# Finer-grained tail of the last layer norm: half-tile residual adds, with scaling and shifting spread over three engines

A Trainium2 kernel in raw Bass, reviewed for correctness before it was run.

## The reference

~~~python
import math
import jax, jax.numpy as jnp
from jax import lax
import numpy as np
D_MODEL = 1024
BATCH = 1
SEQ = 1024
DEPTH = 1
HEAD_DIM = 64
DSA_HEADS = 8
IDX_HEADS = 8
IDX_DIM = 64
TOPK_MAX = 256
SWA_HEADS = 8
SWA_KV_HEADS = 2
WINDOW = 128
BLOCK = 128
MEM_TOKENS = 256
MEM_HEADS = 4
MEM_HEAD_DIM = D_MODEL // MEM_HEADS
D_MIX = (DSA_HEADS + SWA_HEADS) * HEAD_DIM
D_FF = 4 * D_MODEL
ROPE_THETA = 10000.0
LN_EPS = 1e-5
DEEPNORM_ALPHA = (2.0 * DEPTH) ** 0.25
DEEPNORM_BETA = (8.0 * DEPTH) ** -0.25
IN_SIZES = (DSA_HEADS * HEAD_DIM, HEAD_DIM, HEAD_DIM,
            IDX_HEADS * IDX_DIM, IDX_DIM, IDX_HEADS,
            SWA_HEADS * HEAD_DIM, SWA_KV_HEADS * HEAD_DIM, SWA_KV_HEADS * HEAD_DIM)
IN_COLS = sum(IN_SIZES)
kernel_name = "hymba_dsa_swa_sink_deepnorm_layer"
def layer_norm(x, g, b):
    xf = x.astype(jnp.float32)
    mu = jnp.mean(xf, axis=-1, keepdims=True)
    var = jnp.mean(jnp.square(xf - mu), axis=-1, keepdims=True)
    y = (xf - mu) * lax.rsqrt(var + LN_EPS)
    return (y * g.astype(jnp.float32) + b.astype(jnp.float32)).astype(x.dtype)
def rope_tables(positions, dim):
    inv = ROPE_THETA ** (-jnp.arange(0, dim, 2, dtype=jnp.float32) / dim)
    ang = positions.astype(jnp.float32)[..., None] * inv
    return jnp.cos(ang), jnp.sin(ang)
def apply_rope(x, cos, sin):
    half = x.shape[-1] // 2
    xf = x.astype(jnp.float32)
    x1, x2 = xf[..., :half], xf[..., half:]
    c, s = cos[:, :, None, :], sin[:, :, None, :]
    return jnp.concatenate([x1 * c - x2 * s, x2 * c + x1 * s], axis=-1).astype(x.dtype)
def dsa_sparse_attention(q, k, v, iq, ik, iw):
    B, S, H, dh = q.shape
    n_sel = min(TOPK_MAX, S // 4)
    nb = S // BLOCK
    key_pos = jnp.arange(S)
    scale = HEAD_DIM ** -0.5
    idx_scale = (IDX_DIM ** -0.5) * (IDX_HEADS ** -0.5)
    def to_blocks(a):
        return jnp.moveaxis(a.reshape((B, nb, BLOCK) + a.shape[2:]), 1, 0)
    def one_block(args):
        qb, iqb, iwb, start = args
        qpos = start + jnp.arange(BLOCK)
        causal = key_pos[None, :] <= qpos[:, None]
        rel = jax.nn.relu(jnp.einsum('bthd,bsd->bths', iqb, ik).astype(jnp.float32))
        score = jnp.einsum('bths,bth->bts', rel, iwb.astype(jnp.float32)) * idx_scale
        score = jnp.where(causal[None], score, -jnp.inf)
        _, sel = lax.top_k(score, n_sel)
        valid = sel <= qpos[None, :, None]
        k_sel = jax.vmap(lambda kb, ib: kb[ib])(k, sel)
        v_sel = jax.vmap(lambda vb, ib: vb[ib])(v, sel)
        logits = jnp.einsum('bthd,btnd->bthn', qb, k_sel).astype(jnp.float32) * scale
        logits = jnp.where(valid[:, :, None, :], logits, -jnp.inf)
        p = jax.nn.softmax(logits, axis=-1).astype(v.dtype)
        return jnp.einsum('bthn,btnd->bthd', p, v_sel)
    starts = jnp.arange(nb) * BLOCK
    out = lax.map(one_block, (to_blocks(q), to_blocks(iq), to_blocks(iw), starts))
    return jnp.moveaxis(out, 0, 1).reshape(B, S, H * dh)
def swa_sink_attention(q, k, v, sinks):
    B, S, Hq, dh = q.shape
    Hkv = k.shape[2]
    G = Hq // Hkv
    nb = S // BLOCK
    scale = dh ** -0.5
    qb = q.reshape(B, nb, BLOCK, Hkv, G, dh)
    def band(a):
        ab = a.reshape(B, nb, BLOCK, Hkv, dh)
        prev = jnp.pad(ab, ((0, 0), (1, 0), (0, 0), (0, 0), (0, 0)))[:, :-1]
        return jnp.concatenate([prev, ab], axis=2)
    kb, vb = band(k), band(v)
    qpos = jnp.arange(BLOCK)[:, None] + BLOCK
    kpos = jnp.arange(2 * BLOCK)[None, :]
    diff = qpos - kpos
    inband = (diff >= 0) & (diff < WINDOW)
    first = (jnp.arange(nb)[:, None, None] == 0) & (kpos[None] < BLOCK)
    valid = inband[None] & jnp.logical_not(first)
    logits = jnp.einsum('bnqhgd,bnkhd->bnhgqk', qb, kb).astype(jnp.float32) * scale
    logits = jnp.where(valid[None, :, None, None], logits, -jnp.inf)
    sink = jnp.broadcast_to(sinks.astype(jnp.float32).reshape(1, 1, Hkv, G, 1, 1),
                            logits.shape[:-1] + (1,))
    p = jax.nn.softmax(jnp.concatenate([logits, sink], axis=-1), axis=-1)[..., :-1]
    out = jnp.einsum('bnhgqk,bnkhd->bnqhgd', p.astype(v.dtype), vb)
    return out.reshape(B, S, Hq * dh)
def memory_cross_attention(x, mem, wq, wk, wv, wo):
    B, S, _ = x.shape
    M = mem.shape[1]
    q = (x @ wq).reshape(B, S, MEM_HEADS, MEM_HEAD_DIM)
    k = (mem @ wk).reshape(B, M, MEM_HEADS, MEM_HEAD_DIM)
    v = (mem @ wv).reshape(B, M, MEM_HEADS, MEM_HEAD_DIM)
    logits = jnp.einsum('bshd,bmhd->bhsm', q, k).astype(jnp.float32) * (MEM_HEAD_DIM ** -0.5)
    p = jax.nn.softmax(logits, axis=-1).astype(v.dtype)
    o = jnp.einsum('bhsm,bmhd->bshd', p, v).reshape(B, S, MEM_HEADS * MEM_HEAD_DIM)
    return o @ wo
def squared_relu_mlp(x, w_up, w_down):
    return jnp.square(jax.nn.relu(x @ w_up)) @ w_down
def setup_inputs(seed: int = 0) -> dict:
    key = jax.random.key(seed)
    ks = jax.random.split(key, 20)
    f32 = jnp.float32
    n = lambda k, shape, s: jax.random.normal(k, shape, f32) * s
    x = n(ks[0], (BATCH, SEQ, D_MODEL), 1.0)
    mem = n(ks[1], (BATCH, MEM_TOKENS, D_MODEL), 1.0)
    positions = jnp.broadcast_to(jnp.arange(SEQ, dtype=jnp.int32)[None, :], (BATCH, SEQ))
    return {
        "x": x,
        "mem": mem,
        "positions": positions,
        "w_in": n(ks[2], (DEPTH, D_MODEL, IN_COLS), D_MODEL ** -0.5),
        "b_in": n(ks[3], (DEPTH, IN_COLS), 0.01),
        "swa_sinks": n(ks[4], (DEPTH, SWA_HEADS), 0.5),
        "w_o": n(ks[5], (DEPTH, D_MIX, D_MODEL), D_MIX ** -0.5 * DEEPNORM_BETA),
        "ln1_g": 1.0 + n(ks[6], (DEPTH, D_MODEL), 0.02),
        "ln1_b": n(ks[7], (DEPTH, D_MODEL), 0.02),
        "wq_mem": n(ks[8], (DEPTH, D_MODEL, D_MODEL), D_MODEL ** -0.5),
        "wk_mem": n(ks[9], (DEPTH, D_MODEL, D_MODEL), D_MODEL ** -0.5),
        "wv_mem": n(ks[10], (DEPTH, D_MODEL, D_MODEL), D_MODEL ** -0.5),
        "wo_mem": n(ks[11], (DEPTH, D_MODEL, D_MODEL), D_MODEL ** -0.5 * DEEPNORM_BETA),
        "ln2_g": 1.0 + n(ks[12], (DEPTH, D_MODEL), 0.02),
        "ln2_b": n(ks[13], (DEPTH, D_MODEL), 0.02),
        "w_up": n(ks[14], (DEPTH, D_MODEL, D_FF), D_MODEL ** -0.5 * DEEPNORM_BETA),
        "w_down": n(ks[15], (DEPTH, D_FF, D_MODEL), D_FF ** -0.5 * DEEPNORM_BETA),
        "ln3_g": 1.0 + n(ks[16], (DEPTH, D_MODEL), 0.02),
        "ln3_b": n(ks[17], (DEPTH, D_MODEL), 0.02),
    }
def reference(x, mem, positions, w_in, b_in, swa_sinks, w_o, ln1_g, ln1_b,
              wq_mem, wk_mem, wv_mem, wo_mem, ln2_g, ln2_b,
              w_up, w_down, ln3_g, ln3_b):
    B, S, _ = x.shape
    cos, sin = rope_tables(positions, HEAD_DIM)
    offsets = np.cumsum(IN_SIZES)[:-1].tolist()
    h = x
    for l in range(DEPTH):
        proj = h @ w_in[l] + b_in[l]
        dq, dk, dv, iq, ik, iw, sq, sk, sv = jnp.split(proj, offsets, axis=-1)
        dq = apply_rope(dq.reshape(B, S, DSA_HEADS, HEAD_DIM), cos, sin)
        dk = apply_rope(dk.reshape(B, S, 1, HEAD_DIM), cos, sin)[:, :, 0]
        iq = apply_rope(iq.reshape(B, S, IDX_HEADS, IDX_DIM), cos, sin)
        ik = apply_rope(ik.reshape(B, S, 1, IDX_DIM), cos, sin)[:, :, 0]
        o_dsa = dsa_sparse_attention(dq, dk, dv, iq, ik, iw)
        sq = apply_rope(sq.reshape(B, S, SWA_HEADS, HEAD_DIM), cos, sin)
        sk = apply_rope(sk.reshape(B, S, SWA_KV_HEADS, HEAD_DIM), cos, sin)
        sv = sv.reshape(B, S, SWA_KV_HEADS, HEAD_DIM)
        o_swa = swa_sink_attention(sq, sk, sv, swa_sinks[l])
        mix = jnp.concatenate([o_dsa, o_swa], axis=-1) @ w_o[l]
        h = layer_norm(DEEPNORM_ALPHA * h + mix, ln1_g[l], ln1_b[l])
        c = memory_cross_attention(h, mem, wq_mem[l], wk_mem[l], wv_mem[l], wo_mem[l])
        h = layer_norm(DEEPNORM_ALPHA * h + c, ln2_g[l], ln2_b[l])
        m = squared_relu_mlp(h, w_up[l], w_down[l])
        h = layer_norm(DEEPNORM_ALPHA * h + m, ln3_g[l], ln3_b[l])
    return h
_drawn_inputs = setup_inputs
def setup_inputs(seed=0):
    import zlib
    import numpy as np
    out = dict(_drawn_inputs(seed))
    spreads = {}
    factors = {'b_in': 8.0,
     'swa_sinks': 8.0,
     'ln1_g': 2.723,
     'ln1_b': 2.851,
     'ln2_g': 7.972,
     'ln2_b': 7.419,
     'ln3_g': 8.168,
     'ln3_b': 8.213}
    for name, (base, spread) in spreads.items():
        noise = np.random.default_rng([zlib.crc32(name.encode()), seed]).standard_normal(out[name].shape)
        drawn = base * np.exp(spread * noise) if base else spread * noise
        out[name] = __import__('jax').numpy.asarray(drawn.astype(out[name].dtype))
    for name, factor in factors.items():
        out[name] = (out[name] * factor).astype(out[name].dtype)
    return out
~~~

## The kernel before

This version passed the check below.

Parts that the change does not touch are left out, as marked.

~~~python
import numpy as np
import concourse.bass as bass
from concourse import mybir
from concourse.alu_op_type import AluOpType as ALU
from contextlib import ExitStack
F32 = mybir.dt.float32
F32R = mybir.dt.float32r
I32 = mybir.dt.int32
U8 = mybir.dt.uint8
U16 = mybir.dt.uint16
BF16 = mybir.dt.bfloat16
ACT = mybir.ActivationFunctionType
AX = mybir.AxisListType
P = 128
SEQ = 1024
D = 1024
FF = 4096
HEAD = 64
HEADS = 8
MEM = 256
MEM_HEADS = 4
MEM_HEAD = D // MEM_HEADS
TOPK = 256
NT = SEQ // P
NK = D // P
HALF = 512
ALPHA = 2.0 ** 0.25
LN_EPS = 1e-5
SCALE = HEAD ** -0.5
MEM_SCALE = MEM_HEAD ** -0.5
IDX_SCALE = (HEAD ** -0.5) * (HEADS ** -0.5)
MASKED = -1.0e30
FIRST_TOPK_TILE = TOPK // P
V_COLS = HEADS + HEAD + 2 * HEAD
CHUNK = 2048
PIECES = 4
C_V, C_K, C_IQ, C_SQ, C_DQ = 0, 1, 2, 4, 6
C_MEM = 8
C_MIX = C_MEM + 4 * MEM_HEADS
C_G = C_MIX + 4
C_U = C_G + 4
C_MLP = C_U + 4
N_FF = FF // 256
N_PAIRS = N_FF // 2 - 1
C_LAST = C_MLP + N_FF
UNITS = [(f, hf) for f in range(N_FF - 2) for hf in range(2)]
N_SINGLE = len(UNITS)
UNITS += [(f, hf) for hf in range(2) for f in (N_FF - 2, N_FF - 1)]
TWO_PI = 2.0 * np.pi
PI_A = 6.28125
PI_B = float(np.float32(np.round((TWO_PI - PI_A) * 2 ** 20) / 2 ** 20))
PI_C = float(np.float32(TWO_PI - PI_A - PI_B))
ROUND = 1.5 * 2.0 ** 23
PI_DOWN = float(np.nextafter(np.float32(np.pi), np.float32(0)))
# ... lines 55 to 61 left out
ROPE = rope_units()
N_HALVES = 2 * len(ROPE)
N_ROPE_INDEX = 2 + 4
N_ROPE_SWA = N_ROPE_INDEX + 4
INDEX_HALVES = {10: 2, 12: 3, 14: 7, 15: 6, 16: 5, 17: 4}
INDEX_TILES = list(INDEX_HALVES.values())
INDEX_START = {v: HEADS * j for j, v in enumerate(INDEX_HALVES)}
N_INDEX_FIRST = 2
BESIDE_HALF = max(INDEX_HALVES) + 1
WIDE_HALF = BESIDE_HALF
POOL_SPLIT = 6
ROT_IN_PSUM = range(max(INDEX_HALVES) // 2 + 1, len(ROPE) - 1)
ROT = HEAD // 2
BIAS_COLUMN = {("k", 0): 0}
# ... lines 76 to 79 left out
HEAD_ROW = {"keys": 0, "iq": 2 * P, "D": 6 * P, "S": 10 * P}
IDX = [(i, h) for i in INDEX_TILES for h in range(HEADS)]
# ... lines 82 to 89 left out
PAIR = 2
N_BAND = NT + FIRST_TOPK_TILE
BAND_HEADS = [(t, h) for t in range(N_BAND) for h in range(0, HEADS, PAIR)]
NS = len(BAND_HEADS)
PAIRS = HEADS // PAIR
DSA = [(i, h) for i in range(FIRST_TOPK_TILE, NT) for h in range(HEADS)]
ND = len(DSA)
BAND = 2 * P
# ... lines 98 to 103 left out
A_ROPE = 0
A_MEM = A_ROPE + N_HALVES
A_ATT = A_MEM + 10 * MEM_HEADS
A_UP = A_ATT + NT - FIRST_TOPK_TILE
L_ATT = 0
L_GEMM = L_ATT + ND
L_DOWN = L_GEMM + 3 * 2 * NT
T_SWA = 0
T_DSA = []
# ... lines 113 to 116 left out
T_O = _n
T_STAGE = T_O + 2 * NT
N_SEL = NT - FIRST_TOPK_TILE
WIDE = N_SEL - 3
EARLY = WIDE - 1
TOP_BIT = 30
SIGN_BIT = -(1 << 31)
N_EARLY = N_HALVES - WIDE_HALF
LAST_EARLY_BIT = TOP_BIT - N_EARLY + 1
EARLY_TILES = list(range(N_SEL - 1, EARLY - 1, -1))
WIDE_TILES = list(range(N_SEL - 1, WIDE - 1, -1))
COUNTS = [(c, TOP_BIT - j) for j in range(N_EARLY) for c in EARLY_TILES]
N_EARLY_COUNTS = len(COUNTS)
COUNTS += [(c, k) for k in range(LAST_EARLY_BIT - 1, -1, -1) for c in WIDE_TILES]
BEFORE = [max((p for p in range(q) if COUNTS[p][0] == COUNTS[q][0]), default=None) for q in range(len(COUNTS))]
COUNT_FROM, COUNT_TO = 3, 32
# ... lines 133 to 143 left out
NARROW_EARLY, BUDGET_BAND, BUDGET_DSA = 0.9, 1.8, 2.0
FIRST_PRODUCT = 2
# ... lines 146 to 153 left out
PRODUCTS = product_steps()
# ... lines 155 to 169 left out
LAST_USE = last_uses()
N_GEMM = 3 * 2 * NT
SEVEN = (6, 3, 5, 4, 1, 2, 7)
HIDDEN = {1: ((0, 0), (1, 1), ALU.add), 2: ((1, 0), (1, 1), ALU.add), 3: ((0, 0),), 4: ((1, 1),),
          5: ((0, 0), (0, 1), ALU.add), 6: ((1, 0), (0, 0), ALU.subtract), 7: ((0, 1), (1, 1), ALU.subtract)}
DOWN = {1: ((0, 0), (1, 1), ALU.add), 2: ((0, 0),), 3: ((0, 1), (1, 1), ALU.subtract),
        4: ((1, 0), (0, 0), ALU.subtract), 5: ((1, 1),), 6: ((0, 0), (0, 1), ALU.add), 7: ((1, 0), (1, 1), ALU.add)}
RESULT = {1: ((0, 0, 1), (1, 1, 1)), 2: ((1, 0, 1), (1, 1, -1)), 3: ((0, 1, 1), (1, 1, 1)),
          4: ((0, 0, 1), (1, 0, 1)), 5: ((0, 0, -1), (0, 1, 1)), 6: ((1, 1, 1),), 7: ((0, 0, 1),)}
N_SEVEN = 7 * N_PAIRS
# ... lines 180 to 188 left out
def build_layer(nc, a):
# ... lines 190 to 193 left out
    with ctx:
        def sem(name):
            return ctx.enter_context(nc.semaphore(name))
# ... lines 197 to 272 left out
                  for hf in range(2) for j in range(2)}
        relu_buf = [place(f"relu_buf{s}", [P, HALF], F32, 200.5 + 2 * s) for s in range(2)]
        ident = place("ident", [P, P], F32, 204.5)
        swa_mask = place("swa_mask", [P, 2 * P], F32, 205.5)
        causal = place("causal", [P, 2 * P], F32, 206.5)
        bias_qk = place("bias_qk", [P, 14], F32, 207.5)
        sinks = place("sinks", [P, HEADS], F32, 207.5625)
        neg_sinks = place("neg_sinks", [P, HEADS], F32, 207.59375)
        inv_freq = place("inv_freq", [P, 1], F32, 207.625)
        eps = place("eps", [P, 1], F32, 207.65625)
        bn = [place(f"bn{s}", [P, 2, 6], F32, 205.5 + s / 16) for s in range(2)]
        mean_var = [place(f"mean_var{s}", [P, 2], F32, 205.625 + s / 32) for s in range(2)]
        std = [place(f"std{s}", [P, 1], F32, 205.6875 + s / 32) for s in range(2)]
        var_eps = place("var_eps", [P, 1], F32, 205.75)
        rstd0 = place("rstd0", [P, 1], F32, 205.78125)
        newton = place("newton", [P, 1], F32, 205.8125)
        newton2 = place("newton2", [P, 1], F32, 205.84375)
        rstd = place("rstd", [P, 1], F32, 205.875)
        mem_max = [place(f"mem_max{s}", [P, 2], F32, 205.90625 + s / 32) for s in range(2)]
        mem_bias = [place(f"mem_bias{s}", [P, 2], F32, 205.96875 + s / 32) for s in range(2)]
        mem_sum = [place(f"mem_sum{s}", [P, 2], F32, 206.03125 + s / 32) for s in range(2)]
        mem_inv = place("mem_inv", [P, 2], F32, 206.09375)
        banks = ctx.enter_context(nc.psum_tensor("banks", [P, 8 * HALF], F32))
        ring_a = [banks[:, s * HALF:(s + 1) * HALF] for s in range(2)]
        ring_l = [banks[:, (1 + s) * 2 * HALF:(2 + s) * 2 * HALF] for s in range(2)]
        ring_t = [banks[:, (6 + s) * HALF:(7 + s) * HALF] for s in range(2)]
        ring_i = [banks[:, (1 + s) * 2 * HALF:(2 + s) * 2 * HALF] for s in range(3)]
        v_bank = [banks[:, s * HALF:(s + 1) * HALF] for s in range(8)]
        i_full, i_free = sems("i_full", 3), sems("i_free", 3)
        l_full, l_free = sems("l_full", 2), sems("l_free", 2)
        t_full, t_free = sems("t_full", 2), sems("t_free", 2)
        a_full, a_free = sems("a_full", 2), sems("a_free", 2)
        def freed(eng, sem2, n):
            if n >= 2:
                eng.wait_ge(sem2[n % 2], n // 2)
        def filled(eng, sem2, n):
            eng.wait_ge(sem2[n % 2], n // 2 + 1)
        def emptied(eng, sem2, n):
            eng.wait_ge(sem2[n % 2], n // 2 + 1)
        def chunk_used(eng, c):
# ... lines 313 to 372 left out
        swa_scored = sem("swa_scored")
        swa_masked = sem("swa_masked")
        swa_multiplied = sem("swa_multiplied")
        swa_free = sem("swa_free")
        sink_sum = sem("sink_sum")
        sink_done = sem("sink_done")
        hi_done = sem("hi_done")
        x_res_in = sems("x_res_in", 2)
        gb_in = sem("gb_in")
        bn_done = sem("bn_done")
        std_done = sem("std_done")
        ln_done = sem("ln_done")
        mem_bias_done = sem("mem_bias_done")
        mem_prob_done = sem("mem_prob_done")
        sq_done = sem("sq_done")
        hid_hi_done = sem("hid_hi_done")
        hid_ready = sem("hid_ready")
        out_done = sem("out_done")
        raw_up_in = sem("raw_up_in")
        seven_step = sem("seven_step")
        seven_ready = sem("seven_ready")
        hidden_summed = sem("hidden_summed")
        hidden_rounded = sem("hidden_rounded")
        hidden_ready = sem("hidden_ready")
        seven_full = sem("seven_full")
        seven_added = sem("seven_added")
        qk_dram = nc.dram_tensor("qk_dram", [2, 14 * P, SEQ], F32, kind="Internal").ap()
        g_dram = nc.dram_tensor("g_dram", [NK, P, D], F32, kind="Internal").ap()
        u_dram = nc.dram_tensor("u_dram", [NK, P, D], F32, kind="Internal").ap()
        CONSTS = [("ident", ident), ("swa_mask", swa_mask), ("causal", causal),
                  ("bias_qk", bias_qk)]
        N_CONSTS = len(CONSTS) + 2
        def roped_split(eng, r, h):
            if r < POOL_SPLIT:
                eng.wait_ge(q_split, 2 * r + h + 1)
            else:
                eng.wait_ge(q_split_late, 2 * (r - POOL_SPLIT) + h + 1)
# ... lines 410 to 437 left out
        def _(sp):
            def load_gb(n):
                sp.dma_start(gamma[:], a["gamma"][n].partition_broadcast(P)).then_inc(gb_in, 16)
                sp.dma_start(beta[:], a["beta"][n].partition_broadcast(P)).then_inc(gb_in, 16)
            def load_queries(j):
                if j < NT - FIRST_TOPK_TILE:
# ... lines 444 to 491 left out
            for c in range(2, C_MLP + 2):
# ... lines 493 to 523 left out
                if c == C_U + 1:
                    sp.wait_ge(ln_done, NT)
                    load_gb(1)
                if c == 2:
# ... lines 528 to 541 left out
                if f < 2:
                    sp.wait_ge(w_ready, PIECES * (C_MLP + f))
                else:
                    sp.wait_ge(seven_ready, number(f // 2 - 1, (2, 7)[f % 2]) + 1)
                sp.dma_start(raw[f % 2][:], a["w_down"][f]).then_inc(raw_in[f % 2], 16)
            load_down(0)
            load_down(1)
            load_up(2)
            load_up(3)
            for p in range(1, N_PAIRS):
                load_up(2 * p + 2)
                load_down(2 * p)
                load_down(2 * p + 1)
                load_up(2 * p + 3)
            load_down(N_FF - 2)
            load_down(N_FF - 1)
            sp.wait_ge(hidden_ready, 2 * N_SEVEN)
            load_gb(2)
            for t in range(NT):
                sp.wait_ge(ln_done, 2 * NT + t + 1)
                sp.dma_start(a["out"][t], h_buf[:, t, :]).then_inc(out_done, 16)
            sp.wait_ge(out_done, 16 * NT)
        @block.gpsimd
        def _(pool):
            def split_roped(r):
                for h in range(2):
                    pool.wait_ge(q_rounded, 2 * r + h + 1)
                    pool.tensor_tensor(roped[r % 2][h][:].bitcast(F32R), roped[r % 2][h][:],
                                       q_hi[h][:].bitcast(F32), ALU.subtract).then_inc(q_split_late, 1)
            split_before = {C_DQ: (6, 7), C_DQ + 1: (8, 9), C_MEM: (10, 11), C_MEM + 1: (12,), C_MEM + 2: (13,)}
            def split_weights(c, s, n, source):
                for p in range(PIECES):
                    col = slice(p * n // PIECES, (p + 1) * n // PIECES)
                    pool.tensor_scalar(w_hi[s][:, col], source[:, col], 1.0, 1.0, ALU.mult, ALU.mult)\
                        .then_inc(w_rounded, 1)
                for p in range(PIECES):
                    col = slice(p * n // PIECES, (p + 1) * n // PIECES)
                    pool.wait_ge(w_rounded, PIECES * (c - 1) + p + 1)
                    pool.tensor_tensor(w_lo[s][:, col], source[:, col], w_hi[s][:, col].bitcast(F32),
                                       ALU.subtract).then_inc(w_ready, 1)
            for c in range(1, C_MLP + 2):
                s, n = slot_of(c), columns_of(c)
                for r in split_before.get(c, ()):
                    split_roped(r)
                pool.wait_ge(raw_in[c % 2], 16 * (c // 2 + 1))
                if 2 <= c < C_MIX + 2:
                    chunk_used(pool, c - 2)
# ... lines 589 to 593 left out
            steps = [0]
            def chain(ins):
                steps[0] += 1
                ins.then_inc(seven_step, 1)
                pool.wait_ge(seven_step, steps[0])
            def split_up(f):
                pool.wait_ge(raw_up_in, 16 * (f - 1))
                chunk_used(pool, C_MLP + f - 2)
                split_weights(C_MLP + f, f % 2, CHUNK, raw_up)
            def form_weights(p, m):
# ... lines 604 to 607 left out
                for j in range(2):
                    pool.wait_ge(raw_in[j], 16 * ((C_MLP + 2) // 2 + 1 + p))
                if x < 2:
                    chunk_used(pool, C_MLP - 2)
# ... lines 612 to 620 left out
                if p:
                    form_weights(p - 1, 2)
                    form_weights(p - 1, 7)
                    split_up(2 * p + 2)
                form_weights(p, 6)
                form_weights(p, 3)
                if not p:
                    split_up(2)
                form_weights(p, 5)
                form_weights(p, 4)
                split_up(2 * p + 3)
                form_weights(p, 1)
            form_weights(N_PAIRS - 1, 2)
            form_weights(N_PAIRS - 1, 7)
            for j in range(2):
                pool.wait_ge(raw_in[j], 16 * ((C_MLP + 2) // 2 + 1 + N_PAIRS))
                multiplied_seven(pool, N_SEVEN - 1)
                split_weights(C_LAST + j, 2 + j, CHUNK, raw[j])
        @block.tensor
        def _(pe):
            def exact(dst, parts, first=True, final=True):
                for n, (lh, ll, rh, rl) in enumerate(parts):
                    pe.matmul(dst, lh, rh, start=(first and n == 0), stop=False)
                    pe.matmul(dst, lh, rl, start=False, stop=False)
                    last = pe.matmul(dst, ll, rh, start=False, stop=(final and n == len(parts) - 1))
                return last
            def parts_of(c, k):
                s, n = slot_of(c), columns_of(c)
                return [w[s][:, 0:n].rearrange("p (k n) -> p k n", k=k) for w in (w_hi, w_lo)]
            wh, wl = parts_of(C_V, NK)
            for k in range(NK):
                if k % 2 == 0:
                    pe.wait_ge(v_w_ready, k // 2 + 1)
                pe.wait_ge(x_lo_done, k + 1)
                for t in range(NT):
                    tok = slice(t * P, (t + 1) * P)
                    mm = exact(v_bank[t][:, 0:V_COLS], [(x_hi[:, k, tok], x_lo[:, k, tok], wh[:, k, :], wl[:, k, :])],
                               first=(k == 0), final=(k == NK - 1))
                    if k == NK - 1:
                        mm.then_inc(v_full, 1)
            def project(r, j):
                c, _, hf = ROPE[r]
# ... lines 663 to 670 left out
                for k in range(NK):
                    mm = exact(ring_a[n % 2][:], [(wh[:, k, col], wl[:, k, col], x_hi[:, k, tok], x_lo[:, k, tok])],
                               first=(k == 0), final=(k == NK - 1))
                    if k == NK - 1:
                        mm.then_inc(a_full[n % 2], 1)
                    elif n == N_HALVES - 1 and k == NK // 2 - 1:
                        mm.then_inc(x_lo_used, 1)
                    if n in INDEX_START:
                        index_scores(INDEX_START[n] + k)
# ... lines 680 to 700 left out
            def memory_product(use):
# ... lines 702 to 724 left out
                else:
# ... lines 726 to 730 left out
                    mm = exact(dst[:], [(kv_hi[1][:, k, row], kv_lo[1][:, k, row], wh[:, k, col], wl[:, k, col])
                                        for k in range(2)])
                mm.then_inc(a_full[m % 2], 1)
            def swa_scores(g):
                t, h = BAND_HEADS[g]
# ... lines 736 to 747 left out
                for e in range(PAIR):
                    mm = split_scores(ring_s[g % 3][:, e * BAND:(e + 1) * BAND], q_tile[j % 3][:, h + e, :],
                                      key, k0 * P, nk * P)
                mm.then_inc(swa_scored, 1)
            def swa_turn(g):
                nk = keys_of(BAND_HEADS[g][0])[1]
# ... lines 754 to 756 left out
                for b in range(PAIR * nk):
                    e, j = divmod(b, nk)
                    mm = pe.transpose(ring_t[m % 2][:, b * P:(b + 1) * P],
                                      band_prob[g % 4][:, e * BAND + j * P:e * BAND + (j + 1) * P], ident[:])
                mm.then_inc(t_full[m % 2], 1)
            def swa_values(g):
                t, h = BAND_HEADS[g]
# ... lines 764 to 768 left out
                for b in range(PAIR * nk):
                    e, j = divmod(b, nk)
                    mm = pe.matmul(swa_out[:, (h + e) * HEAD:(h + e + 1) * HEAD],
                                   band_prob_t[g % 4][:, b * P:(b + 1) * P],
                                   v_all[:, k0 + j, v0:v0 + HEAD], start=(j == 0), stop=(j == nk - 1))
                mm.then_inc(swa_multiplied, 1)
            def scores(d):
                i, h = DSA[d]
# ... lines 777 to 783 left out
                if nk * P > HALF:
                    normalised(pe, N_BAND - 1)
                split_scores(ring_l[m % 2], q_tile[j % 3][:, h, :], 0, 0, nk * P).then_inc(l_full[m % 2], 1)
            def turn_probs(d):
                nk = DSA[d][0] + 1
                pe.wait_ge(prob_done, NS + d + 1)
                for g in range((nk + 3) // 4):
                    m = T_DSA[d] + g
                    freed(pe, t_free, m)
                    for j in range(4 * g, min(4 * g + 4, nk)):
                        mm = pe.transpose(ring_t[m % 2][:, (j % 4) * P:(j % 4 + 1) * P],
                                          prob[d % 2][:, j * P:(j + 1) * P], ident[:])
                    mm.then_inc(t_full[m % 2], 1)
            def times_values(d):
                i, h = DSA[d]
# ... lines 799 to 803 left out
                for j in range(i + 1):
                    mm = pe.matmul(ring_a[m % 2][:, h * HEAD:(h + 1) * HEAD], prob_t[d % 2][:, j * P:(j + 1) * P],
                                   v_all[:, j, HEADS:HEADS + HEAD], start=(j == 0), stop=(j == i))
                mm.then_inc(a_full[m % 2] if h == HEADS - 1 else pv_done, 1)
            def turn_tile(n, block_of):
                for g in range(2):
                    freed(pe, t_free, n + g)
                    for j in range(4):
                        mm = pe.transpose(ring_t[(n + g) % 2][:, j * P:(j + 1) * P],
                                          block_of(4 * g + j), ident[:])
                    mm.then_inc(t_full[(n + g) % 2], 1)
            def turn_o(t):
                normalised(pe, t)
                normalised(pe, NT + t)
                turn_tile(T_O + 2 * t, lambda k: h_buf[:, t, k * P:(k + 1) * P])
            def turn_result(stage, t):
# ... lines 820 to 824 left out
                else:
                    pe.wait_ge(ln_done, (stage // 2) * NT + t + 1)
                    turn_tile(n, lambda k: h_buf[:, t, k * P:(k + 1) * P])
            def act_split(stage, t):
# ... lines 829 to 831 left out
            def product(g):
# ... lines 833 to 838 left out
                for kh in range(2):
                    wh, wl = parts_of(c + kh, 4)
                    mm = exact(ring_l[n % 2][:, 0:HALF],
                               [(act_hi[:, t, 4 * kh + k, :], act_lo[:, t, 4 * kh + k, :],
                                 wh[:, k, :], wl[:, k, :]) for k in range(4)],
                               first=(kh == 0), final=(kh == 1))
                mm.then_inc(l_full[n % 2], 1)
            def up(u, j):
                f, hf = UNITS[u]
# ... lines 848 to 878 left out
            def down_pair(u):
                parts = []
                for v in (u, u + 1):
                    j = UNITS[v][0] % 2
                    parts.append((hid_hi[v % 2], hid_lo[v % 2]) +
                                 tuple(w[2 + j][:].rearrange("p (k n) -> p k n", k=2) for w in (w_hi, w_lo)))
                    pe.wait_ge(w_ready, PIECES * (C_LAST + j))
                pe.wait_ge(hid_ready, 2 * (u - N_SINGLE) + 2)
                pe.wait_ge(seven_added, 4 * N_SEVEN)
                for tt in range(4):
                    n = L_DOWN + 4 * ((u - N_SINGLE) // 2) + tt
                    freed(pe, l_free, n)
                    tok = slice(tt * P, (tt + 1) * P)
                    for half in range(2):
                        col = slice(half * HALF, (half + 1) * HALF)
                        for v, (hh, hl, wh, wl) in enumerate(parts):
                            if tt == 0 and half == 0 and v == 1:
                                pe.wait_ge(hid_ready, 2 * (u - N_SINGLE) + 4)
                            mm = exact(ring_l[n % 2][:, col],
                                       [(hh[:, j, tok], hl[:, j, tok], wh[:, j, col], wl[:, j, col])
                                        for j in range(2)], first=(v == 0), final=(v == 1))
                    mm.then_inc(l_full[n % 2], 1)
            project_pairs(0, len(ROPE))
            for n in range(NS + ND + 3):
                if n < NS:
                    swa_scores(n)
                elif n < NS + ND:
                    scores(n - NS)
                uses = products_at(n)
                for use in uses[0:1]:
                    memory_product(use)
                if 0 <= n - 3 < NS:
                    swa_turn(n - 3)
                if 0 <= n - 2 - NS < ND:
                    turn_probs(n - 2 - NS)
                for use in uses[1:2]:
                    memory_product(use)
                if 0 <= n - 4 < NS:
                    swa_values(n - 4)
                if 0 <= n - 3 - NS:
# ... lines 919 to 957 left out
        def _(act):
            act.wait_ge(raw_in[0], 16)
            for p in range(PIECES):
                col = v_piece(p)
                act.activation(w_hi[0][:, col], raw[0][:, col], ACT.Copy).then_inc(v_w_rounded, 1)
            for k in range(NK):
                act.wait_ge(x_in[k], 16)
                act.activation(x_hi[:, k, :], x_raw[k][:], ACT.Copy).then_inc(x_hi_done, 1)
            act.wait_ge(trig_steps, 1)
            act.activation(sin[:], angle[:], ACT.Sin).then_inc(trig_done, 1)
# ... lines 968 to 970 left out
            def round_roped(r, h):
                act.wait_ge(rope_done, 2 * r + h + 1)
                if r >= 1:
                    act.wait_ge(qk_stored[(r - 1) % 2], 64 * ((r - 1) // 2 + 1))
                    roped_split(act, r - 1, h)
                act.activation(q_hi[h][:], roped[r % 2][h][:], ACT.Copy).then_inc(q_rounded, 1)
            def store_roped(r, part, h):
                _, what, hf = ROPE[r]
# ... lines 979 to 1018 left out
            def round_mem():
                act.wait_ge(mem_in, 16)
                act.wait_ge(x_lo_used, 1)
                act.activation(mem_hi[:], mem_raw[:], ACT.Copy).then_inc(mem_hi_done, 1)
            for r in range(len(ROPE)):
                for v in (2 * r, 2 * r + 1):
# ... lines 1025 to 1034 left out
            def move_memory(use):
# ... lines 1036 to 1043 left out
                if what < 2:
                    if h:
                        filled(act, a_full, m - 10 + 4)
                    act.activation(kv_hi[what][:], ring_a[m % 2][:], ACT.Copy).then_inc(kv_hi_done, 1)
                    return
                e = 8 * h + what - 2
# ... lines 1050 to 1147 left out
            def root(n):
                act.wait_ge(bn_done, n + 1)
                act.activation(std[n % 2][:], mean_var[n % 2][:, 1:2], ACT.Sqrt, bias=eps[:])\
                    .then_inc(std_done, 1)
            normalised(act, 2 * NT - 1)
            load_x(0)
# ... lines 1154 to 1156 left out
            for g in range(N_GEMM):
                stage, ch, t = g // (2 * NT), g // NT % 2, g % NT
                if stage == 1:
# ... lines 1160 to 1164 left out
                    for hh in range(2):
                        col = slice(hh * MEM, (hh + 1) * MEM)
                        e = act.activation(dst[:, col], ring_l[n % 2][:, col], ACT.Exp, scale=MEM_SCALE,
                                           bias=mem_bias[g % 2][:, hh:hh + 1],
                                           accum_out=mem_sum[g % 2][:, hh:hh + 1])
                    e.then_inc(l_free[n % 2], 1)
                if g + 2 < NT:
                    round_groups(T_O + 2 * (g + 2), g + 2)
# ... lines 1173 to 1179 left out
            def rectify(q):
                filled(act, a_full, A_UP + q)
                if q >= 2 * N_SINGLE + 2:
                    act.wait_ge(hid_ready, q - 2 * N_SINGLE - 1)
                act.activation(relu_buf[q % 2][:], ring_a[(A_UP + q) % 2][:], ACT.Relu)\
                    .then_inc(a_free[(A_UP + q) % 2], 1)
# ... lines 1186 to 1189 left out
            def rectify_up(p, hf, odd, j):
# ... lines 1191 to 1195 left out
                elif odd and j == 0:
                    act.wait_ge(ln_done, 2 * NT)
                act.activation(hidden[hf, odd][:, j, :], ring_a[n % 2][:], ACT.Relu).then_inc(a_free[n % 2], 1)
            def round_seventh(p, m, halves=range(2)):
# ... lines 1200 to 1203 left out
                for j in halves:
                    source = hidden_sum[x % 2][:, j, :]
                    if len(HIDDEN[m]) == 1:
                        hf, odd = HIDDEN[m][0]
                        act.wait_ge(sq_done, 2 * (4 * p + 2 * odd + hf) + j + 1)
                        source = hidden[hf, odd][:, j, :]
                    act.activation(hid_hi[x % 2][:, j, :], source, ACT.Copy).then_inc(hidden_rounded, 1)
            for j in range(2):
                rectify_up(0, 0, 0, j)
# ... lines 1213 to 1236 left out
            for q in (2 * N_SINGLE, 2 * N_SINGLE + 1):
                round_hidden(q)
            for q in (2 * N_SINGLE + 2, 2 * N_SINGLE + 3):
                rectify(q)
                round_hidden(q)
            u = N_SINGLE + 2
            for q in (2 * u, 2 * u + 1):
                rectify(q)
            for t in range(4):
                root(2 * NT + t)
            for q in (2 * u, 2 * u + 1):
                filled(act, l_full, L_DOWN + 3)
                round_hidden(q)
            for q in (2 * u + 2, 2 * u + 3):
                rectify(q)
                round_hidden(q)
            for t in range(4, NT):
                root(2 * NT + t)
        @block.vector
        def _(dve):
            steps = [0]
            def chain(ins):
                steps[0] += 1
                ins.then_inc(dve_step, 1)
                dve.wait_ge(dve_step, steps[0])
            def then(ins):
                steps[0] += 1
                ins.then_inc(dve_step, 1)
                return steps[0]
            def split_v_weights(p):
                col = v_piece(p)
                dve.wait_ge(v_w_rounded, p + 1)
                dve.tensor_tensor(w_lo[0][:, col], raw[0][:, col], w_hi[0][:, col].bitcast(F32), ALU.subtract)\
                    .then_inc(v_w_ready, 1)
            def split_x(k):
                dve.wait_ge(x_hi_done, k + 1)
                dve.tensor_tensor(x_lo[:, k, :], x_raw[k][:], x_hi[:, k, :].bitcast(F32), ALU.subtract)\
# ... lines 1274 to 1289 left out
            chain(dve.scalar_tensor_tensor(out=angle[:], in0=turns[:], scalar=-PI_C, in1=angle[:],
                                           op0=ALU.mult, op1=ALU.add))
            dve.tensor_scalar(angle[:], angle[:], PI_DOWN, -PI_DOWN, ALU.min, ALU.max).then_inc(trig_steps, 1)
            dve.wait_ge(trig_steps, 1)
            chain(dve.tensor_scalar(turns[:], angle[:], -1.0, None, ALU.mult))
# ... lines 1295 to 1320 left out
            def rope_second(r):
# ... lines 1322 to 1330 left out
                c1 = then(dve.scalar_tensor_tensor(out=turned, in0=src, scalar=b, in1=sin[:, tok],
                                                   op0=ALU.add, op1=ALU.mult))
                dve.wait_ge(dve_step, c1)
                emptied(dve, a_free, n - 1)
                dve.tensor_tensor(roped[s][0][:], roped[s][0][:], turned, ALU.subtract)\
# ... lines 1336 to 1391 left out
            def tally(c, compare, limit, start):
                if len(written) >= 2:
                    dve.wait_ge(dve_step, written[-2])
                i = FIRST_TOPK_TILE + c
                width = (i + 1) * P
# ... lines 1397 to 1681 left out
            for g in range(N_GEMM + 2):
# ... lines 1683 to 1687 left out
                if stage == 0:
                    dve.wait_ge(x_res_in[g % 2], 16 * (g // 2 + 1))
                    dve.scalar_tensor_tensor(out=h_buf[:, t, col], in0=x_res[g % 2][:], scalar=ALPHA,
                                             in1=ring_l[n % 2][:, 0:HALF], op0=ALU.mult, op1=ALU.add)\
                        .then_inc(l_free[n % 2], 1)
                elif stage == 1:
                    if g >= 2 * NT + 2:
# ... lines 1695 to 1700 left out
                elif stage == 2:
                    dve.wait_ge(ln_done, t + 1)
                    dve.scalar_tensor_tensor(out=h_buf[:, t, col], in0=h_buf[:, t, col], scalar=ALPHA,
                                             in1=ring_l[n % 2][:, 0:HALF], op0=ALU.mult, op1=ALU.add)\
                        .then_inc(l_free[n % 2], 1)
                if stage in (0, 2) and ch == 1:
                    emptied(dve, l_free, n)
# ... lines 1708 to 1724 left out
            def split_hidden(q):
                dve.wait_ge(hid_hi_done, q - 2 * N_SINGLE + 1)
                dve.tensor_tensor(hid_lo[q // 2 % 2][:, q % 2, :], relu_buf[q % 2][:],
                                  hid_hi[q // 2 % 2][:, q % 2, :].bitcast(F32), ALU.subtract)\
# ... lines 1729 to 1733 left out
            def sum_hidden(p, m):
                x = number(p, m)
                first, second, op = HIDDEN[m]
                dve.wait_ge(sq_done, max(2 * (4 * p + 2 * odd + hf) + 2 for hf, odd in (first, second)))
                multiplied_seven(dve, x - 2)
                dve.tensor_tensor(hidden_sum[x % 2][:], hidden[first][:], hidden[second][:], op)\
                    .then_inc(hidden_summed, 1)
            def low_hidden(p, m, halves=range(2)):
                x = number(p, m)
                for j in halves:
# ... lines 1744 to 1747 left out
                    dve.tensor_tensor(hid_lo[x % 2][:, j, :], source, hid_hi[x % 2][:, j, :].bitcast(F32),
                                      ALU.subtract).then_inc(hidden_ready, 1)
            def add_seventh(p, m, tiles=range(4)):
                x = number(p, m)
                for tt in tiles:
                    g = 4 * x + tt
                    dve.wait_ge(seven_full, g + 1)
                    for hf, ch, way in RESULT[m]:
                        out = h_buf[:, 4 * hf + tt, ch * HALF:(ch + 1) * HALF]
                        y = last_writer(x, hf, ch)
                        if y is None:
                            dve.wait_ge(ln_done, NT + 4 * hf + tt + 1)
                            ins = dve.scalar_tensor_tensor(out=out, in0=out, scalar=ALPHA, in1=ring_m[g % 6][:],
                                                           op0=ALU.mult, op1=ALU.add if way > 0 else ALU.subtract)
                        else:
                            dve.wait_ge(seven_added, 4 * y + tt + 1)
                            ins = dve.tensor_tensor(out, out, ring_m[g % 6][:], ALU.add if way > 0 else ALU.subtract)
                    ins.then_inc(seven_added, 1)
            for p in range(N_PAIRS):
                square_up(p, 0, 0, 0)
# ... lines 1768 to 1809 left out
                square(q)
            low_hidden(p, 7)
            add_seventh(p, 2)
            add_seventh(p, 7)
            for q in (2 * N_SINGLE, 2 * N_SINGLE + 1):
                split_hidden(q)
            def add_down(n, t):
                filled(dve, l_full, n)
                dve.wait_ge(seven_added, 4 * N_SEVEN)
                dve.tensor_tensor(h_buf[:, t, :], h_buf[:, t, :], ring_l[n % 2][:], ALU.add)\
                    .then_inc(l_free[n % 2], 1)
            for u in (N_SINGLE, N_SINGLE + 2):
                for q in (2 * u + 2, 2 * u + 3):
                    square(q)
                    split_hidden(q)
                if u == N_SINGLE:
                    for q in (2 * u + 4, 2 * u + 5):
                        square(q)
                for tt in range(4):
                    t = 2 * (u - N_SINGLE) + tt
                    n = L_DOWN + t
                    add_down(n, t)
                    emptied(dve, l_free, n)
                    moments(2 * NT + t, t)
                    if u == N_SINGLE and tt == 3:
                        for q in (2 * u + 4, 2 * u + 5):
                            split_hidden(q)
                    if t:
                        norm(2 * NT + t - 1, t - 1)
            norm(3 * NT - 1, NT - 1)
INPUTS = ("x", "x_t", "mem_t", "positions", "w_v", "w_k", "w_iq", "w_dq", "w_sq", "bias_qk", "bias_v", "sinks",
          "wk_mem", "wv_mem", "wq_mem", "wo_mem", "w_o", "w_up", "w_down", "gamma", "beta",
          "ident", "swa_mask", "causal", "inv_freq")
def k_tiles(w):
    return np.ascontiguousarray(w.reshape(-1, P, w.shape[1]).transpose(1, 0, 2))
def lay_out(x, mem, positions, w_in, b_in, swa_sinks, w_o, ln1_g, ln1_b, wq_mem, wk_mem, wv_mem, wo_mem,
            ln2_g, ln2_b, w_up, w_down, ln3_g, ln3_b):
    g = {}
    g["x"] = x[0].reshape(NT, P, D)
    g["x_t"] = x[0].T.reshape(NK, P, SEQ)
    g["mem_t"] = k_tiles(mem[0].T)
    g["positions"] = positions[0]
    at = np.cumsum([0, HEADS * HEAD, HEAD, HEAD, HEADS * HEAD, HEAD, HEADS, HEADS * HEAD, 2 * HEAD, 2 * HEAD])
    w, b = w_in[0], b_in[0]
    names = ("dq", "dk", "dv", "iq", "ik", "iw", "sq", "sk", "sv")
    part = {n: (w[:, at[i]:at[i + 1]], b[at[i]:at[i + 1]]) for i, n in enumerate(names)}
    g["w_v"] = k_tiles(np.concatenate([part[n][0] for n in ("iw", "dv", "sv")], axis=1)).reshape(P, -1)
    g["bias_v"] = np.concatenate([part[n][1] for n in ("iw", "dv", "sv")])
# ... lines 1858 to 1883 left out
    g["inv_freq"] = np.tile(inv, P // (HEAD // 2)).reshape(P, 1)
    return {n: np.ascontiguousarray(g[n]) for n in INPUTS}
def kernel(**inputs):
# ... lines 1887 to 1890 left out
    for name, array in lay_out(**{n: np.asarray(v) for n, v in inputs.items()}).items():
        arrays[f"{name}_dram"] = array
        aps[name] = nc.dram_tensor(f"{name}_dram", array.shape, mybir.dt.from_np(array.dtype),
                                   kind="ExternalInput").ap()
    aps["out"] = nc.dram_tensor("out_dram", (NT, P, D), F32, kind="ExternalOutput").ap()
# ... lines 1896 to 1899 left out
~~~

## The change

The change shortens the end of the kernel. For the last four token tiles, the vector engine adds each half of the down projection as soon as its PSUM bank is finished, and takes its statistics while the tensor engine fills the other half. For tiles 4 to 6 the vector engine forms only `(x - mean) * gamma` and the reciprocal deviation; the scalar engine then multiplies by it, and the pool engine adds `beta`. Tile 7 is finished on the vector engine in two halves, each stored as soon as it is ready.

~~~diff
--- before.py
+++ after.py
@@ -287,8 +287,9 @@
         rstd0 = place("rstd0", [P, 1], F32, 205.78125)
         newton = place("newton", [P, 1], F32, 205.8125)
         newton2 = place("newton2", [P, 1], F32, 205.84375)
         rstd = place("rstd", [P, 1], F32, 205.875)
+        last_rstd = [place(f"last_rstd{s}", [P, 1], F32, 206.125 + s / 32) for s in range(2)]
         mem_max = [place(f"mem_max{s}", [P, 2], F32, 205.90625 + s / 32) for s in range(2)]
         mem_bias = [place(f"mem_bias{s}", [P, 2], F32, 205.96875 + s / 32) for s in range(2)]
         mem_sum = [place(f"mem_sum{s}", [P, 2], F32, 206.03125 + s / 32) for s in range(2)]
         mem_inv = place("mem_inv", [P, 2], F32, 206.09375)
@@ -387,8 +388,12 @@
         sq_done = sem("sq_done")
         hid_hi_done = sem("hid_hi_done")
         hid_ready = sem("hid_ready")
         out_done = sem("out_done")
+        half_down = sem("half_down")
+        last_rstd_done = sem("last_rstd_done")
+        last_scaled = sem("last_scaled")
+        last_shifted = sem("last_shifted")
         raw_up_in = sem("raw_up_in")
         seven_step = sem("seven_step")
         seven_ready = sem("seven_ready")
         hidden_summed = sem("hidden_summed")
@@ -556,12 +561,19 @@
             load_down(N_FF - 2)
             load_down(N_FF - 1)
             sp.wait_ge(hidden_ready, 2 * N_SEVEN)
             load_gb(2)
-            for t in range(NT):
-                sp.wait_ge(ln_done, 2 * NT + t + 1)
+            for t in range(NT - 1):
+                if t < 4:
+                    sp.wait_ge(ln_done, 2 * NT + t + 1)
+                else:
+                    sp.wait_ge(last_shifted, 2 * (t - 3))
                 sp.dma_start(a["out"][t], h_buf[:, t, :]).then_inc(out_done, 16)
-            sp.wait_ge(out_done, 16 * NT)
+            for half in range(2):
+                col = slice(half * HALF, (half + 1) * HALF)
+                sp.wait_ge(ln_done, 2 * NT + 5 + half)
+                sp.dma_start(a["out"][NT - 1][:, col], h_buf[:, NT - 1, col]).then_inc(out_done, 16)
+            sp.wait_ge(out_done, 16 * (NT + 1))
         @block.gpsimd
         def _(pool):
             def split_roped(r):
                 for h in range(2):
@@ -635,8 +647,14 @@
             for j in range(2):
                 pool.wait_ge(raw_in[j], 16 * ((C_MLP + 2) // 2 + 1 + N_PAIRS))
                 multiplied_seven(pool, N_SEVEN - 1)
                 split_weights(C_LAST + j, 2 + j, CHUNK, raw[j])
+            for t in range(4, NT - 1):
+                pool.wait_ge(last_scaled, t - 3)
+                for half in range(2):
+                    col = slice(half * HALF, (half + 1) * HALF)
+                    pool.tensor_tensor(h_buf[:, t, col], h_buf[:, t, col], beta[:, col], ALU.add)\
+                        .then_inc(last_shifted, 1)
         @block.tensor
         def _(pe):
             def exact(dst, parts, first=True, final=True):
                 for n, (lh, ll, rh, rl) in enumerate(parts):
@@ -896,8 +914,10 @@
                                 pe.wait_ge(hid_ready, 2 * (u - N_SINGLE) + 4)
                             mm = exact(ring_l[n % 2][:, col],
                                        [(hh[:, j, tok], hl[:, j, tok], wh[:, j, col], wl[:, j, col])
                                         for j in range(2)], first=(v == 0), final=(v == 1))
+                        if half == 0 and u > N_SINGLE:
+                            mm.then_inc(half_down, 1)
                     mm.then_inc(l_full[n % 2], 1)
             project_pairs(0, len(ROPE))
             for n in range(NS + ND + 3):
                 if n < NS:
@@ -1251,8 +1271,12 @@
                 rectify(q)
                 round_hidden(q)
             for t in range(4, NT):
                 root(2 * NT + t)
+                if t < NT - 1:
+                    act.wait_ge(last_rstd_done, t - 3)
+                    act.activation(h_buf[:, t, :], h_buf[:, t, :], ACT.Copy, scale=last_rstd[t % 2][:])\
+                        .then_inc(last_scaled, 1)
         @block.vector
         def _(dve):
             steps = [0]
             def chain(ins):
@@ -1824,8 +1848,10 @@
                     split_hidden(q)
                 if u == N_SINGLE:
                     for q in (2 * u + 4, 2 * u + 5):
                         square(q)
+                if u > N_SINGLE:
+                    break
                 for tt in range(4):
                     t = 2 * (u - N_SINGLE) + tt
                     n = L_DOWN + t
                     add_down(n, t)
@@ -1835,9 +1861,56 @@
                         for q in (2 * u + 4, 2 * u + 5):
                             split_hidden(q)
                     if t:
                         norm(2 * NT + t - 1, t - 1)
-            norm(3 * NT - 1, NT - 1)
+            norm(2 * NT + 3, 3)
+            def add_half(t, half):
+                n, col = L_DOWN + t, slice(half * HALF, (half + 1) * HALF)
+                if half == 0:
+                    dve.wait_ge(half_down, t - 3)
+                else:
+                    filled(dve, l_full, n)
+                ins = dve.tensor_tensor(h_buf[:, t, col], h_buf[:, t, col], ring_l[n % 2][:, col], ALU.add)
+                if half == 0:
+                    dve.wait_ge(dve_step, then(ins))
+                else:
+                    ins.then_inc(l_free[n % 2], 1)
+                    emptied(dve, l_free, n)
+                return then(dve.bn_stats(bn[t % 2][:, half, :], h_buf[:, t, col]))
+            def last_norm(t):
+                s = t % 2
+                dve.wait_ge(bn_done, 2 * NT + t + 1)
+                if t >= 6:
+                    dve.wait_ge(last_scaled, t - 5)
+                c1 = then(dve.tensor_scalar(var_eps[:], mean_var[s][:, 1:2], LN_EPS, None, ALU.add))
+                dve.wait_ge(std_done, 2 * NT + t + 1)
+                c2 = then(dve.reciprocal(rstd0[:], std[s][:]))
+                c3 = then(dve.scalar_tensor_tensor(out=h_buf[:, t, :], in0=h_buf[:, t, :],
+                                                   scalar=mean_var[s][:, 0:1], in1=gamma[:],
+                                                   op0=ALU.subtract, op1=ALU.mult))
+                dve.wait_ge(dve_step, max(c1, c2))
+                chain(dve.scalar_tensor_tensor(out=newton[:], in0=rstd0[:], scalar=rstd0[:], in1=var_eps[:],
+                                               op0=ALU.mult, op1=ALU.mult))
+                chain(dve.tensor_scalar(newton2[:], newton[:], -0.5, 1.5, ALU.mult, ALU.add))
+                dve.wait_ge(dve_step, c3)
+                if t < NT - 1:
+                    dve.tensor_tensor(last_rstd[s][:], newton2[:], rstd0[:], ALU.mult).then_inc(last_rstd_done, 1)
+                    dve.wait_ge(last_rstd_done, t - 3)
+                    return
+                chain(dve.tensor_tensor(last_rstd[s][:], newton2[:], rstd0[:], ALU.mult))
+                for half in range(2):
+                    col = slice(half * HALF, (half + 1) * HALF)
+                    dve.scalar_tensor_tensor(out=h_buf[:, t, col], in0=h_buf[:, t, col], scalar=last_rstd[s][:],
+                                             in1=beta[:, col], op0=ALU.mult, op1=ALU.add).then_inc(ln_done, 1)
+            dve.wait_ge(ln_done, 2 * NT + 4)
+            for t in range(4, NT):
+                add_half(t, 0)
+                if t > 4:
+                    last_norm(t - 1)
+                c = add_half(t, 1)
+                dve.wait_ge(dve_step, c)
+                dve.bn_aggr(mean_var[t % 2][:], bn[t % 2][:]).then_inc(bn_done, 1)
+            last_norm(NT - 1)
 INPUTS = ("x", "x_t", "mem_t", "positions", "w_v", "w_k", "w_iq", "w_dq", "w_sq", "bias_qk", "bias_v", "sinks",
           "wk_mem", "wv_mem", "wq_mem", "wo_mem", "w_o", "w_up", "w_down", "gamma", "beta",
           "ident", "swa_mask", "causal", "inv_freq")
 def k_tiles(w):
~~~

## The check

The check is the build for the chip, then a run in the instruction-level simulator with its race detector on. The run must end, and the outputs must be finite and agree with the reference within bounds. The ways it can end:

A. it passes
B. a data race: two accesses to the same memory (SBUF, PSUM or DRAM) that nothing orders, a PSUM bank conflict among them
C. a semaphore race: a wait that different increments can meet, or an increment or clear that is not ordered with a wait and can change what the wait sees
D. deadlock or hang: instructions wait on each other for ever, whether the build finds the cycle, the simulator stops, or the run times out
E. NaN or inf turns up in an output or on the way
F. wrong values: finite, but they differ from the reference by more than the check allows
G. a read of memory that was never written or still holds another tile's data, or an access out of bounds
H. the build refuses the kernel: no space, an operand or instruction that the hardware rules do not allow, or a check of the builder such as low-precision accumulation
I. the chip stops the program with an error

## The review, before the run

Each item gives the suspicion and the line that settles it.

**PSUM halves.** `ring_l[s]` spans two banks: half 0 is bank 2 or 4, half 1 is bank 3 or 5. The vector engine reads half 0 while the tensor engine writes half 1, so no bank is shared.
- `half_down` is attached to the last matmul of half 0, after the `v` loop. It fires only for `u > N_SINGLE`, so it counts 1 to 4. The waits `t - 3` for t = 4..7 are 1 to 4.
- Half 1 waits on `filled(dve, l_full, n)`, as before.
- The slot is released once, by `ins.then_inc(l_free[n % 2], 1)` on half 1. The half 0 read has already been waited on through `dve.wait_ge(dve_step, then(ins))`, so `freed` on the tensor engine covers both reads.

**Statistics buffers.** `bn[t % 2]` is rewritten at tile t. Its reader `bn_aggr` of t-2 was waited on through `bn_done` in the norm of t-2, one trip earlier.
- `mean_var[t % 2]` has two readers. The scalar engine's `root` is covered by the `std_done` wait. The vector reads are covered by `max(c1, c2)` and `c3`.
- The half 0 `bn_stats` is not waited on alone. The later `dve.wait_ge(dve_step, c)` uses the running total, so it is included.
- `bn_done` stands at 2·NT+4 after tile 3. Each new tile adds one, which matches `root(2 * NT + t)`.

**Scratch.** `var_eps`, `rstd0`, `newton` and `newton2` are single buffers. Every reader is chained or waited on before the next `last_norm`. The final product is waited on through `last_rstd_done` or `chain`. `dve.wait_ge(ln_done, 2 * NT + 4)` closes the handover from `norm(2 * NT + 3, 3)`.

**`last_rstd`.** There are two slots. Tile 6 reuses slot 0 after `last_scaled >= 1`, when tile 4 has been scaled. Tile 7 reuses slot 1 after `last_scaled >= 2`. The address, 206.125 KiB plus 32 bytes per slot, lies past `mem_inv` and inside the long-dead `swa_mask`, like its neighbours.

**`h_buf` handover.** `c3` is waited on before the instruction that raises `last_rstd_done`, so the scalar engine sees the finished product. The pool waits for `last_scaled >= t - 3`. SP waits for `last_shifted` 2, 4 and 6, two increments per tile. For tile 7, `ln_done` becomes 2·NT+5 and then 2·NT+6, matching the two store waits. The first store reads columns the second vector instruction does not write.

**`beta` on the pool.** There is no direct `gb_in` wait in the pool block. The order is inherited from pool to scalar to vector, provided the vector engine waited for the third load. The wait is in omitted lines, but tiles 0 to 3 already depend on it.

**Output count.** Seven whole stores plus two halves make nine, and the final wait is `16 * (NT + 1)`, which is 144.

**Deadlock.** On the scalar engine, `root(t)` precedes the scaling of t. That scaling needs `last_norm(t)`, which runs in trip t+1 and needs only `half_down` and `std_done(t)`. `last_norm(7)` needs `root(7)`, which follows the scaling of tile 6, already released in trip 7. No cycle remains. The `break` comes after the last `square` and `split_hidden` calls, so the tensor engine still receives its operands. Moving `norm(2 * NT + 3, 3)` before tile 4 is safe, because `root(2 * NT + 3)` precedes the scalar engine's later hidden work.

**Numerics.** The result is still `(x - mean) * gamma * rstd + beta`, with the same Newton step. Only the engine doing each fp32 product or sum changes.

**Operands.** Each vector add has one PSUM input. The pool touches only SBUF. The Trainium skill's page "ScalarE: Activation LUTs" allows scale as a [128,1] per-partition pointer operand.

**Least trust.** `ACT.Copy` with `scale=last_rstd[t % 2][:]` deserves the least, since the visible code otherwise uses Copy without a scale. The hidden `gb_in` wait and the omitted semaphore count follow, with four more semaphores.

Chances: A 89%, B 4%, C 1%, D 1%, E 0.5%, F 1.5%, G 1%, H 1.5%, I 0.5%.

Forecast: A

## The result

The version passed the check. It also gave the right result on a Trainium2 chip.

## An earlier try

An earlier version of this change deadlocked:

~~~text
DeadlockException: Deadlock detected!
simulate(): machine quiescent with 55 timeline(s) still parked — deadlock:
  core 0 I-10537: parked on DeviceAcquire { device: Engine { engine: PE, component: WAIT_STAGE }, role: OTHER, parts: DeviceParts { mask: 65535, mode: 0 } }
  core 0 I-10537: parked on SemWait { wait: SyncWait { sync_type: semaphore, id: 108, ant_name: Some("l_free0"), wait_mode: sem_ge_imm, wait_value: Some(51), wait_reg: None }, receive_overhead_ns: 29 }
  core 0 I-10538: parked on DeviceAcquire { device: Engine { engine: PE, component: WAIT_STAGE }, role: OTHER, parts: DeviceParts { mask: 65535, mode: 0 } }
  core 0 I-10539: parked on DeviceAcquire { device: Engine { engine: PE, component: WAIT_STAGE }, role: OTHER, parts: DeviceParts { mask: 65535, mode: 0 } }
  core 0 I-10540: parked on DeviceAcquire { device: Engine { engine: PE, component: WAIT_STAGE }, role: OTHER, parts: DeviceParts { mask: 65535, mode: 0 } }
  core 0 I-10541: parked on DeviceAcquire { device: Engine { engine: PE, component: WAIT_STAGE }, role: OTHER, parts: DeviceParts { mask: 65535, mode: 0 } }
[cut]
~~~

From that version to this one:

~~~diff
--- before.py
+++ after.py
@@ -1864,20 +1864,23 @@
                         norm(2 * NT + t - 1, t - 1)
             norm(2 * NT + 3, 3)
             def add_half(t, half):
                 n, col = L_DOWN + t, slice(half * HALF, (half + 1) * HALF)
                 if half == 0:
                     dve.wait_ge(half_down, t - 3)
                 else:
                     filled(dve, l_full, n)
                 ins = dve.tensor_tensor(h_buf[:, t, col], h_buf[:, t, col], ring_l[n % 2][:, col], ALU.add)
-                added = then(ins)
-                dve.wait_ge(dve_step, added)
+                if half == 0:
+                    dve.wait_ge(dve_step, then(ins))
+                else:
+                    ins.then_inc(l_free[n % 2], 1)
+                    emptied(dve, l_free, n)
                 return then(dve.bn_stats(bn[t % 2][:, half, :], h_buf[:, t, col]))
             def last_norm(t):
                 s = t % 2
                 dve.wait_ge(bn_done, 2 * NT + t + 1)
                 if t >= 6:
                     dve.wait_ge(last_scaled, t - 5)
                 c1 = then(dve.tensor_scalar(var_eps[:], mean_var[s][:, 1:2], LN_EPS, None, ALU.add))
                 dve.wait_ge(std_done, 2 * NT + t + 1)
                 c2 = then(dve.reciprocal(rstd0[:], std[s][:]))
~~~

## Which parts matter

Each of these was run through the same check:

- the change without its part at lines 560 to 639 (from `for t in range(NT):`) of the kernel before: deadlocked ("DeadlockException: Deadlock detected! / simulate(): machine quiescent with 5 timeline(s) still parked — deadlock: /   core 0 I-16984: parked on SemWait { wait: SyncWait { sync_type: semaphore, id: 97, ant_name: Some("barrier_Pool_Activation_PE_DVE_SP_release"), wait_mode: sem_ge_imm, wait_value: Some(1), wait_reg: None }, receive_overhead_ns: 4 }")
- the change without its part at lines 1828 to 1839 (from `for tt in range(4):`) of the kernel before: deadlocked ("DeadlockException: Deadlock detected! / simulate(): machine quiescent with 23 timeline(s) still parked — deadlock: /   core 0 I-12714: parked on SemWait { wait: SyncWait { sync_type: semaphore, id: 185, ant_name: Some("last_rstd_done"), wait_mode: sem_ge_imm, wait_value: Some(1), wait_reg: None }, receive_overhead_ns: 8 }")

## Why

**The slot release.** The riskiest part is the split read of `ring_l`, and the earlier try decides it. `ND` is 6·8 = 48, so `L_GEMM` is 48 and `L_DOWN` is 48 + 48 = 96. Tile t therefore uses n = 96 + t.

In the earlier try `add_half` raised only `dve_step`, and nothing raised `l_free` for tiles 4 to 7.
- On the tensor engine, `freed` lets n = 100 and n = 101 through, because tiles 2 and 3 had released their slots. At n = 102 (tile 6) it waits for `l_free0` to reach 102 // 2 = 51. The parked PE wait shows exactly that value.
- On the vector engine, the owner of the missing increment is `add_half(4, 1)`, in trip 4. It had already run without raising `l_free`.
- By the count, the vector engine's own stop comes later in its code, at `half_down` >= 3 in trip 6. That increment sits on matmuls behind the tensor engine's wait. The vector engine's parked line is not among those printed.

The final version puts `ins.then_inc(l_free[n % 2], 1)` on the half 1 add. `emptied(dve, l_free, n)` then also holds `bn_stats` until that add has landed. The half 0 read was already waited on through `dve_step`, so this one release covers both banks. Releasing on half 0 instead would let the tensor engine into a bank still to be read (not run).

**Reading half a slot.** `half_down` is attached after the `v` loop, so the sum is complete. It is raised only for `u > N_SINGLE`, four times, against waits of 1 to 4. The vector engine reads bank 2 or 4 while the tensor engine writes bank 3 or 5. Raising it on the first `v` would expose a partial sum (not run).

**The store counts.** `ln_done` is 20 after tile 3 and gains only two more, from tile 7, so it ends at 22. The new stores wait on `last_shifted` 2, 4, 6 and then on `ln_done` 21 and 22. Nine stores give 144, which is `16 * (NT + 1)`.

In the run without the SP and pool part, the old loop waits for 2·8 + t + 1. Values 21 and 22 arrive, but t = 6 needs 23, which nobody raises. That run deadlocked. Its printed line is an end barrier, which fits one engine never arriving; SP's own wait is not printed.

**The handover of `h_buf`.** The vector engine waits on `c3` before issuing the instruction that raises `last_rstd_done`. The scalar engine waits for that, then raises `last_scaled`; the pool waits for `last_scaled`. Without the vector part, the scalar engine parks on `last_rstd_done` >= 1, as printed, because the old vector code has no such increment.

**Small buffers.**
- `last_rstd` slots are rewritten only after `dve.wait_ge(last_scaled, t - 5)`: 1 for tile 6 and 2 for tile 7.
- `std[t % 2]` is rewritten by `root(2 * NT + t)` after `bn_done` of t. For tiles 6 and 7, that `bn_aggr` is issued after `last_norm(t - 2)` has waited on its `reciprocal` through `max(c1, c2)`; for tiles 4 and 5 the reader is in the old `norm`, before the wait for `ln_done` at 20.
- `bn` is ordered by the `bn_done` wait in the norm of t - 2, and `mean_var` by the waits there on `std_done` and `c3`.

The `last_scaled` wait states this order directly. Without it the order would rest on `std_done` alone, whose `root` of t follows the scaling of t - 2 in the scalar engine's program order (not run).

**What is not settled.** The runs with parts left out are coarse; no run removes a single one of the new waits. The pool has no visible wait on the load of `beta`. As far as the code is shown, its order comes through the vector engine, whose `gb_in` wait is in omitted lines. No timing is shown.

## On a chip

This version also gave the right result on a Trainium2 chip. The overlap rests on the halves being in different banks: the Trainium skill's page "PSUM — Partial Sum Buffer" reports such accesses running clean, while two engines on one bank and quadrant at the same time raise an error. A right result does not prove every ordering; for that, the evidence is the simulator's race detector and the waits in the code.

## The review in hindsight

The review forecast A, and A was right. Its deciding step was: "The slot is released once, by `ins.then_inc(l_free[n % 2], 1)` on half 1", together with the remark that the half 0 read is already waited on. That is exactly the line whose absence deadlocked the earlier try. Its counts of `last_shifted`, `ln_done` and `out_done` agree with the passing run, and its `ln_done` count also explains the deadlock of the run with the old store loop.

There is one real flaw in the deadlock paragraph. It says `last_norm(t)` "needs only `half_down` and `std_done(t)`". The code also has `dve.wait_ge(last_scaled, t - 5)` for tiles 6 and 7, the only new wait of the vector engine on the scalar engine's scaling. The review lists it under `last_rstd` but leaves it out of the search for a cycle. Adding it changes nothing: tile 6 waits for the scaling of tile 4, released by `last_norm(4)` in trip 5, and tile 7 for that of tile 5, released by `last_norm(5)` in trip 6.

The review also passes over reuse of `std`, which is safe through `bn_done`.

The place it trusted least, `ACT.Copy` with a pointer scale, was sound in the check and on the chip.

## What to carry to other kernels

When one consumer of a ring slot is split into several reads, check that the last read still raises the slot's free semaphore and that this release covers the earlier reads. Work out the producer's wait value: in the earlier try the missing release showed when the ring came round, two tiles later. When work moves between engines, recount every semaphore whose increments move with it, and check each old waiter against the new final value. Draw the cycle search with every new wait in it, including those that only guard a small buffer.
